# A change to a kernel

A Trainium2 kernel in raw Bass. Each change is traced through the code before it is run; then its result is given, and at the end why.

## The inputs

From the reference program:

~~~python
D_MODEL = 1024
BATCH = 1
SEQ = 512
DEPTH = 2
HEAD_DIM = 64
Q_BLOCK = 128
ROPE_THETA = 10000.0
NORM_EPS = 1e-6
A_HEADS = 4
A_V_DIM = 2 * HEAD_DIM
B_HEADS = 8
B_PATTERNS = ((128, 1), (512, 4), (2048, 16))
C_HEADS = 4
C_NOPE_DIM = 64
C_ROPE_DIM = 32
C_V_DIM = 128
C_Q_RANK = 384
C_KV_RANK = 256
D_HEADS = 4
D_HEAD_DIM = 128
MIX_WIDTH = A_HEADS * A_V_DIM + B_HEADS * HEAD_DIM
EVEN_WIDTHS = (A_HEADS * 2 * HEAD_DIM, A_HEADS * 2 * HEAD_DIM, A_HEADS * A_V_DIM,
               B_HEADS * HEAD_DIM, B_HEADS * HEAD_DIM, B_HEADS * HEAD_DIM)
ODD_WIDTHS = (C_Q_RANK, C_KV_RANK, C_ROPE_DIM,
              D_HEADS * D_HEAD_DIM, D_HEADS * D_HEAD_DIM, D_HEADS * D_HEAD_DIM)
EVEN_IN = 3072
ODD_IN = 2208
D_FF = 2816
CONV_WIDTH = 3
N_EVEN = (DEPTH + 1) // 2
N_ODD = DEPTH // 2
kernel_name = "hybrid_diff_dilated_mla_stickbreak_trunk"
_drawn_inputs = setup_inputs
def setup_inputs(seed: int = 0) -> dict:
    key = jax.random.key(seed)
    ks = iter(jax.random.split(key, 32))
    def dense(shape, fan_in):
        return jax.random.normal(next(ks), shape, jnp.float32) * (fan_in ** -0.5)
    def gain(shape):
        return 1.0 + 0.02 * jax.random.normal(next(ks), shape, jnp.float32)
    def small(shape, std):
        return std * jax.random.normal(next(ks), shape, jnp.float32)
    return {
        "x": jax.random.normal(next(ks), (BATCH, SEQ, D_MODEL), jnp.float32),
        "mix_norm_g": gain((DEPTH, D_MODEL)),
        "ffn_norm_g": gain((DEPTH, D_MODEL)),
        "final_norm_g": gain((D_MODEL,)),
        "ab_w_in": dense((N_EVEN, D_MODEL, EVEN_IN), D_MODEL),
        "a_lambda_q1": small((N_EVEN, HEAD_DIM), 0.1),
        "a_lambda_k1": small((N_EVEN, HEAD_DIM), 0.1),
        "a_lambda_q2": small((N_EVEN, HEAD_DIM), 0.1),
        "a_lambda_k2": small((N_EVEN, HEAD_DIM), 0.1),
        "a_subln_g": gain((N_EVEN, A_V_DIM)),
        "ab_w_out": dense((N_EVEN, MIX_WIDTH, D_MODEL), MIX_WIDTH),
        "cd_w_in": dense((N_ODD, D_MODEL, ODD_IN), D_MODEL),
        "c_q_norm_g": gain((N_ODD, C_Q_RANK)),
        "c_w_uq": dense((N_ODD, C_Q_RANK, C_HEADS * (C_NOPE_DIM + C_ROPE_DIM)), C_Q_RANK),
        "c_kv_norm_g": gain((N_ODD, C_KV_RANK)),
        "c_w_ukv": dense((N_ODD, C_KV_RANK, C_HEADS * (C_NOPE_DIM + C_V_DIM)), C_KV_RANK),
        "cd_w_out": dense((N_ODD, MIX_WIDTH, D_MODEL), MIX_WIDTH),
        "ffn_w_up": dense((DEPTH, D_MODEL, 2 * D_FF), D_MODEL),
        "ffn_conv_w": dense((DEPTH, CONV_WIDTH, D_FF), CONV_WIDTH),
        "ffn_conv_b": small((DEPTH, D_FF), 0.01),
        "ffn_w_down": dense((DEPTH, D_FF, D_MODEL), D_FF),
    }
def setup_inputs(seed=0):
    import zlib
    import numpy as np
    out = dict(_drawn_inputs(seed))
    spreads = {}
    factors = {'ffn_norm_g': 2.963,
     'final_norm_g': 2.995,
     'a_lambda_q1': 8.0,
     'a_subln_g': 4.072,
     'c_q_norm_g': 8.0,
     'c_kv_norm_g': 8.0,
     'ffn_conv_b': 8.0}
    for name, (base, spread) in spreads.items():
        noise = np.random.default_rng([zlib.crc32(name.encode()), seed]).standard_normal(out[name].shape)
        drawn = base * np.exp(spread * noise) if base else spread * noise
        out[name] = __import__('jax').numpy.asarray(drawn.astype(out[name].dtype))
    for name, factor in factors.items():
        out[name] = (out[name] * factor).astype(out[name].dtype)
    return out
~~~

## The kernel

This version passes the check below. Parts that the changes do not touch are left out, as marked.

~~~python
import math
from contextlib import ExitStack
import concourse.bass as bass
from concourse import mybir
SEQ, DM, DFF = 512, 1024, 2816
NT = SEQ // 128
KT = DM // 128
FT = DFF // 128
UNIT = 2048
LO_COLS = 512
IN_COLS = 4 * 384
EPS = 1e-6
# ... lines 13 to 20 left out
W_C = W_D23 + 2
W_UQ = W_C + 3
W_UKV = W_UQ + 1
W_OUT1 = W_UKV + 1
W_UP1 = W_OUT1 + 4
# ... lines 26 to 30 left out
def trunk_program(nc, x_in, weights, consts, masks, vectors, gains, out):
# ... lines 32 to 35 left out
    with ExitStack() as ctx:
# ... lines 37 to 103 left out
        q_split, k_high, k_low = (nc.alloc_sbuf_tensor_at(n, [128, 2, SEQ], f32r, offset=split_at + 4 * 2 * SEQ * j)
                                  for j, n in enumerate(("q_split", "k_high", "k_low")))
        ps = ctx.enter_context(nc.psum_tensor("ps", [128, 8, 512], f32))
# ... lines 107 to 110 left out
        w_hi_ready, w_lo_ready, mm_done = sem("w_hi_ready"), sem("w_lo_ready"), sem("mm_done")
# ... lines 112 to 128 left out
        act_hi, act_lo = [[sem(f"{n}{l}") for l in range(2)] for n in ("act_hi", "act_lo")]
        half_turned, half_hi, half_lo, early_added = sem("half_turned"), sem("half_hi"), sem("half_lo"), sem("early_added")
        d_k, latent_sum, dv_copied, c_copied, c_squared, c_turned, c_hi, c_lo, q_scaled, kv_scaled, c_roped = (
            sem(n) for n in ("d_k", "latent_sum", "dv_copied", "c_copied", "c_squared", "c_turned", "c_hi", "c_lo",
                             "q_scaled", "kv_scaled", "c_roped"))
        d_q, d_scores, d_soft, d_sp, d_arg, d_exp, d_turned, d_copied, d_pv, d_out = (
            sem(n) for n in ("d_q", "d_scores", "d_soft", "d_sp", "d_arg", "d_exp", "d_turned", "d_copied", "d_pv", "d_out"))
        front_added, front_squared, front_scaled, rstd_ready = (
            sem(n) for n in ("front_added", "front_squared", "front_scaled", "rstd_ready"))
        act_own, dve_own, pool_own = sem("act_own"), sem("dve_own"), sem("pool_own")
        block = ctx.enter_context(nc.Block())
        class Own:
            def __init__(self, eng, steps):
                self.eng, self.steps, self.n, self.shift = eng, steps, 0, 0
            def mark(self, ins):
                ins.then_inc(self.steps, 1)
                self.n += 1
                return self.n
            def wait(self, value):
                self.eng.wait_ge(self.steps, self.shift + value)
            def link(self, ins):
                self.wait(self.mark(ins))
            def loop(self, i, turns, marks):
                start, self.shift = self.n, i * marks
                def end():
                    assert self.n - start == marks, self.n - start
                    self.n, self.shift = start + turns * marks, 0
                return end
        def load_x(eng, t):
            eng.dma_start(x[:, t, :], x_in[0, t * 128:(t + 1) * 128, :]).then_inc(x_loaded[t], 16)
        def norm_base(k):
            return 4 * (k - 1)
        def unit(k):
            return k // 2, k % 2, 128 * (k // 2 + 1)
        X_STEPS, A_FREE, B_FREE = (4, 5, 7, 8), 6, 8
        FIRST_BANK = (6, 7, 2, 3)
        FIRST_TURN = (0, 2, 4, 0)
        BOTH = (0, 1)
        D_PROJECT = {0: (0, 5), 1: (5, 10), 2: (10, 15), 3: (15, 20), 4: (20, 24), 5: (24, 28), 6: (28, 32)}
        D_FILL = {7: (("q", 0, (0,)),), 8: (("q", 1, (0,)),), 9: (("q", 0, (1,)), ("q", 1, (1,))), 10: (("q", 2, BOTH),),
                  11: (("q", 3, BOTH),), 12: (("kv", 0, (0,)), ("kv", 1, (0,))), 13: (("kv", 0, (1,)), ("kv", 1, (1,))),
                  14: (("kv", 2, BOTH),), 15: (("kv", 3, BOTH),)}
        C_BANK = (0, 1, 4, 5, 2)
        UQ_BANK = (0, 1, 4, 5)
        UKV_BANK = (2, 6, 0, 4)
        O_BANK = (2, 3, 0, 1)
        def latents_ending(n):
            return [(kind, t) for kind, t, parts in D_FILL.get(n, ()) if 1 in parts]
        def d_unit(n):
            p, (i, m, w) = n // 8, unit(n % 8)
            return (p, i, m, w) if p == 0 else (p, 3 - i, m, 128 * (4 - i))
# ... lines 180 to 186 stand in the diff
        OUT_FILL = {0: 1, 2: 2, 3: 3, 4: 4, 5: 5, 7: 6}
        OUT_ADD = {0: 0, 1: 1, 3: 2, 4: 3, 5: 4, 6: 5, 8: 6}
        @block.sync
        def _(sp):
            def load(m, slot, used=UNIT):
                sp.dma_start(w_raw[:, slot, 0:used], weights[m, :, 0:used]).then_inc(w_loaded[slot], 16)
            sp.dma_start(cst[:, 0:C_CMUL], consts[:, 0:C_CMUL]).then_inc(ident_loaded, 16)
            sp.dma_start(w_raw[:, 0, 0:768], weights[0, :, 0:768]).then_inc(first_loaded, 16)
            sp.dma_start(w_raw[:, 0, 768:IN_COLS], weights[0, :, 768:IN_COLS]).then_inc(w_loaded[0], 16)
            load_x(sp, 1)
            load_x(sp, 2)
            load(1, 1, IN_COLS)
            load_x(sp, 3)
            sp.dma_start(cst[:, C_CMUL:], consts[:, C_CMUL:]).then_inc(cst_loaded, 16)
            sp.dma_start(vec[:, :], vectors).then_inc(vec_loaded, 16)
            sp.dma_start(masks_f32, masks).then_inc(mask_loaded, 16)
            with sp.Fori(1, n_tiles // 2) as j:
                for slot in range(2):
                    sp.wait_ge(w_lo_ready, 2 * j + slot - 1)
                    sp.dma_start(w_raw[:, slot, :].unsqueeze(1),
                                 weights[ds(2 * j + slot, 1), :, :].rearrange("m p n -> p m n"))\
                      .then_inc(w_loaded[slot], 16)
            if n_tiles % 2:
                sp.wait_ge(w_lo_ready, n_tiles - 2)
                load(n_tiles - 1, (n_tiles - 1) % 2)
            for t in range(NT):
                sp.wait_ge(front_scaled, t + 1)
                sp.wait_ge(src_ready, 4 * NT + t + 1)
                sp.dma_start(out[0, t * 128:(t + 1) * 128, :], final[:, t, :]).then_inc(out_stored, 16)
            sp.wait_ge(out_stored, 16 * NT)
        @block.gpsimd
        def _(pool):
            own = Own(pool, pool_own)
            def split_lo(m, slot, used=UNIT, step=LO_COLS):
                pool.wait_ge(w_hi_ready, m + 1)
                for c in range(0, used, step):
                    cols = slice(c, c + step)
                    ins = pool.tensor_tensor(w_lo[:, slot, cols], w_raw[:, slot, cols],
                                             w_hi[:, slot, cols].bitcast(f32), ALU.subtract)
                ins.then_inc(w_lo_ready, 1)
            def split_range(a, b):
                b = min(b, n_tiles)
                if a >= b:
                    return
                if a % 2:
                    split_lo(a, 1)
                    a += 1
                if b - a >= 2:
                    with pool.Fori(0, (b - a) // 2) as j:
                        for slot in range(2):
                            split_lo(2 * j + (a + slot), slot)
                if (b - a) % 2:
                    split_lo(b - 1, 0)
            def rope_tile(g, t):
                pool.wait_ge(part_sum, 4 * g + (t + 1))
                src = y[:, t, ds(384 * g, 256)].rearrange("p (m d) -> p m d", m=4)
                t1, t2 = (tmp[:, j, 256 * (t % 2):256 * (t % 2) + 256].rearrange("p (m d) -> p m d", m=4) for j in range(2))
                cos, sin = (tab[:, t, :].unsqueeze(1).broadcast_to([128, 4, 64]) for tab in (cos64, sin64))
                own.mark(pool.tensor_tensor(t1, src, cos, ALU.mult))
                own.mark(pool.tensor_tensor(t2[:, :, 0:32], src[:, :, 32:64], sin[:, :, 0:32], ALU.mult))
                own.link(pool.tensor_tensor(t2[:, :, 32:64], src[:, :, 0:32], sin[:, :, 32:64], ALU.mult))
                q_dst, k_dst = stage_q(t), stage_k(t)
                pool.tensor_tensor(q_dst, t1[:, 0:2, :], t2[:, 0:2, :], ALU.add).then_inc(rope_ready, 1)
                k1, k2 = (tt[:, 2:4, :].unsqueeze(2).broadcast_to([128, 2, 2, 64]) for tt in (t1, t2))
                pool.tensor_tensor(k_dst, k1, k2, ALU.add).then_inc(rope_ready, 1)
            pool.wait_ge(cst_loaded, 16)
            for t in range(2):
                rope_tile(0, t)
            with pool.Fori(1, 8) as g:
                end = own.loop(g - 1, 7, 12)
                pool.wait_ge(qk_turned, 3 * g)
                for t in range(NT):
                    pool.wait_ge(rope_ready, 8 * g + 2 * t - 2)
                    rope_tile(g, t)
                end()
# ... lines 262 to 268 stand in the diff
            t1 = c_tmp[:, 0, 0:128].rearrange("p (t d) -> p t d", t=NT).unsqueeze(2)
            t2 = c_tmp[:, 1, 0:128].rearrange("p (t d) -> p t d", t=NT).unsqueeze(2)
            c4, s4 = cos32.unsqueeze(2), sin32.unsqueeze(2)
            own.mark(pool.tensor_tensor(t1, kr4, c4, ALU.mult))
            own.mark(pool.tensor_tensor(t2[:, :, :, 0:16], kr4[:, :, :, 16:], s4[:, :, :, 0:16], ALU.mult))
            own.link(pool.tensor_tensor(t2[:, :, :, 16:], kr4[:, :, :, 0:16], s4[:, :, :, 16:], ALU.mult))
            own.link(pool.tensor_tensor(kr4, t1, t2, ALU.add))
            k4 = k_tok.rearrange("p t (h d) -> p t h d", h=4)
            pool.tensor_copy(k4[:, :, :, 64:96], kr4.broadcast_to([128, NT, 4, 32])).then_inc(c_roped, 1)
            for t in range(NT):
                pool.wait_ge(q_scaled, t + 1)
                q4 = q_tok[:, t, :].rearrange("p (h d) -> p h d", h=4)[:, :, 64:96]
                t1, t2 = (c_tmp[:, j, 128 * t:128 * t + 128].rearrange("p (h d) -> p h d", h=4) for j in range(2))
                c4, s4 = (tab[:, t, :].unsqueeze(1).broadcast_to([128, 4, 32]) for tab in (cos32, sin32))
                own.mark(pool.tensor_tensor(t1, q4, c4, ALU.mult))
                own.mark(pool.tensor_tensor(t2[:, :, 0:16], q4[:, :, 16:], s4[:, :, 0:16], ALU.mult))
                own.link(pool.tensor_tensor(t2[:, :, 16:], q4[:, :, 0:16], s4[:, :, 16:], ALU.mult))
                ins = pool.tensor_tensor(q4, t1, t2, ALU.add)
            ins.then_inc(c_roped, 1)
            split_range(W_OUT1, n_tiles)
        @block.scalar
        def _(sc):
            own = Own(sc, act_own)
            def split_hi(slot, fill, used=UNIT):
                sc.wait_ge(w_loaded[slot], 16 * fill)
                sc.activation(w_hi[:, slot, 0:used], w_raw[:, slot, 0:used], ACT.Copy).then_inc(w_hi_ready, 1)
            def split_piece(m, a, b, last):
                sc.wait_ge(w_loaded[m % 2], 16 * (m // 2 + 1))
                ins = sc.activation(w_hi[:, m % 2, a:b], w_raw[:, m % 2, a:b], ACT.Copy)
                if last:
                    ins.then_inc(w_hi_ready, 1)
            def split_after(n):
                if n + 2 < n_tiles:
                    sc.wait_ge(mm_done, 4 * (n + 1))
                    split_hi(n % 2, n // 2 + 2)
            def split_after_in_loop(i, n0):
                sc.wait_ge(mm_done, 8 * i + 4 * (n0 + 1))
                split_hi(n0 % 2, i + (n0 // 2 + 2))
            gains_asked = [0]
            def load_gain():
                g = gains_asked[0]
                sc.dma_start(gain[:, :], gains[:, g, :]).then_inc(gain_loaded, 16)
                gains_asked[0] += 1
            roots = [0]
            def root(a, b):
                sc.wait_ge(var_ready, roots[0] + 1)
                roots[0] += 1
                sc.activation(sd[:, a:b], var[:, a:b], ACT.Sqrt).then_inc(sd_ready, 1)
            def inverse_root(a, b):
                sc.wait_ge(var_ready, roots[0] + 1)
                roots[0] += 1
                own.link(sc.activation(sd[:, a:b], var[:, a:b], ACT.Ln))
# ... lines 321 to 363 left out
            def late_half(l):
                n0, place = (W_OUT1, 0) if l else (W_OUT0, 4)
# ... lines 366 to 465 left out
            def attention_c(h, g):
# ... lines 467 to 470 left out
                for k in range(9):
                    if k < 8:
                        exp_unit("C", g, k)
                    if EARLY_FILL[g].get(k - 1) == 3:
                        split_after(W_OUT1)
# ... lines 476 to 596 left out
            def turned_high(c):
                sc.wait_ge(c_turned, c + 1)
                sc.activation(hT_hi[:, c, :], ps[:, C_BANK[c], :], ACT.Copy, scale=vec[:, V_CG + c:V_CG + c + 1])\
                  .then_inc(c_hi, 1)
            for n in range(17):
# ... lines 602 to 634 left out
                if n == 15:
                    sc.wait_ge(mm_done, 4 * (W_C + 2))
                    split_piece(W_UQ, 0, 1152, True)
# ... lines 638 to 641 left out
            split_piece(W_UKV, 0, 1536, True)
# ... lines 643 to 645 left out
            split_after(W_UQ)
            for t in range(NT):
                half_high(8 + t + 1, O_BANK[t], 4, t)
            split_after(W_UKV)
# ... lines 650 to 653 left out
            norm(3, W_OUT1 + 2)
# ... lines 655 to 676 left out
        def _(ve):
# ... lines 678 to 701 left out
            def split_lo(m, slot, used=UNIT):
                ve.wait_ge(w_hi_ready, m + 1)
                ve.tensor_tensor(w_lo[:, slot, 0:used], w_raw[:, slot, 0:used], w_hi[:, slot, 0:used].bitcast(f32),
                                 ALU.subtract).then_inc(w_lo_ready, 1)
# ... lines 706 to 719 left out
            def scale_x(k, t, dst):
                if dst is xn and t >= 2:
                    ve.wait_ge(turned, 8 * turns[0] + 2 * (t - 1))
                ve.scalar_tensor_tensor(xn[:, t % 2, :] if dst is xn else dst[:, t, :], x[:, t, :],
# ... lines 724 to 784 left out
            def late_half(l):
                for t in range(NT):
                    if t == 3:
                        add_early(W_OUT1 if l else W_OUT0, 7)
# ... lines 789 to 829 left out
            def attention_a(g):
                split_lo(2 * g + 3, 1, IN_COLS)
# ... lines 832 to 834 left out
                split_lo(2 * g + 4, 0, IN_COLS)
# ... lines 836 to 853 left out
            def attention_b(g, more, between={}):
                for k in range(9):
# ... lines 856 to 872 left out
                    if k == 1:
                        split_lo(2 * g + 3, 1, IN_COLS if more else UNIT)
                    if k == 5 and more:
                        split_lo(2 * g + 4, 0, UNIT if more == "last" else IN_COLS)
# ... lines 877 to 885 left out
            def attention_c(h, g):
                for s in range(2):
                    ve.wait_ge(qk_turned, 24 + 4 * (g - 8) + 2 * s + 2)
                    ve.tensor_copy(qk[0:96, 2 + s, :], ps[0:96, 5 + 2 * s, :]).then_inc(kT_ready, 1)
                    if s == 0:
                        add_early(W_OUT1, 4 * (g - 8), 2)
                for k in range(11):
# ... lines 893 to 896 left out
                    f = EARLY_FILL[g].get(k)
                    if f is not None:
                        add_early(W_OUT1, f)
# ... lines 900 to 974 left out
            first_part_low(slice(768, IN_COLS), w_lo_ready)
# ... lines 976 to 981 left out
            split_lo(1, 1, IN_COLS)
# ... lines 983 to 997 left out
            split_lo(2, 0, IN_COLS)
# ... lines 999 to 1023 left out
            with ve.Fori(0, 4) as g:
                end = own.loop(g, 4, 12)
                attention_a(g)
                end()
            variance(0, 16, 1.0 / 128)
            def sub_norm(t, h):
                o = y[:, t, 384 * h:384 * h + 128]
                ins = ve.scalar_tensor_tensor(o, o, rstd[:, 4 * t + h:4 * t + h + 1], sub_gain[:, :], ALU.mult, ALU.mult)
                if h == 3:
                    ins.then_inc(src_ready, 1)
            def sub_norms(first, steps):
                return {k: lambda n=first + j: sub_norm(n // 4, n % 4) for j, k in enumerate(steps)}
            between = {4: {3: lambda: refine(0, 16), **sub_norms(0, range(4, 9))}, 5: sub_norms(5, range(9)),
                       6: sub_norms(14, range(2))}
            for g, more in ((4, "first"), (5, "next"), (6, "last"), (7, "")):
                attention_b(g, more, between.get(g, {}))
            late_half(0)
            norm(1, W_OUT0 + 2)
            mlp(0, W_UP0)
            norm(2, W_DQK - 2)
            def d_key(h):
                ve.wait_ge(mm_done, 4 * ((W_DQK, W_DQK + 1, W_D23, W_D23 + 1)[h]) + 4)
                ve.tensor_copy(dk[:, h, :], ps[:, (1, 3, 5, 5)[h], :]).then_inc(d_k, 1)
            for h in range(2):
                d_key(h)
            for t in range(NT):
                ve.wait_ge(mm_done, 4 * (W_DV + 1) + t + 1)
                ve.tensor_copy(dv[:, t, :], ps[:, 4 + t, :]).then_inc(dv_copied, 1)
            def copy_latent(what):
                j, t, a, b = c_fill(what)
                ve.wait_ge(latent_sum, j + 1)
                ve.tensor_copy(c_tok[:, t, a:b], ps[:, 4 + j % 2, 0:b - a]).then_inc(c_copied, 1)
            def copy_turned(n):
                p, i, m, w = d_unit(n)
                ve.wait_ge(d_turned, n + 1)
                if n >= 2:
                    ve.wait_ge(d_pv, n - 1)
                ve.tensor_copy(probsT[:, m, 0:w], ps[:, 2 + m, 0:w]).then_inc(d_copied, 1)
            def copy_out(n):
                p, i, m, w = d_unit(n)
                ve.wait_ge(d_pv, n + 2)
                ve.tensor_copy(o_D[:, i, 256 * p:256 * p + 256], ps[:, 6 + n // 2 % 2, 0:256]).then_inc(d_out, 1)
            def turned_low(c):
                ve.wait_ge(c_hi, c + 1)
                ve.scalar_tensor_tensor(hT_lo[:, c, :], ps[:, C_BANK[c], :], vec[:, V_CG + c:V_CG + c + 1],
                                        hT_hi[:, c, :].bitcast(f32), ALU.mult, ALU.subtract).then_inc(c_lo, 1)
            for n in range(16):
                p, i, m, w = d_unit(n)
                ve.wait_ge(d_soft, n + 1)
                sp_ = d_sums[:, m, 0:w]
                ve.scalar_tensor_tensor(sp_, ps[:, m, 0:w], 0.0, tmp[:, m, 0:w], ALU.max, ALU.add).then_inc(d_sp, 1)
# ... lines 1075 to 1082 stand in the diff
                    copy_turned(n - 2)
                if n >= 5 and n % 2:
                    copy_out(n - 5)
                if n == 12:
                    ve.wait_ge(c_squared, 4)
# ... lines 1088 to 1094 stand in the diff
            copy_turned(15)
            copy_out(12)
            ve.wait_ge(c_squared, 8)
            variance(4, 8, 1.0 / 256)
            for c in range(3, 5):
                turned_low(c)
            copy_out(14)
            for t in range(NT):
                ve.wait_ge(mm_done, 4 * (W_C + 2) + 2 * t + 2)
                ve.tensor_scalar(q_tok[:, t, :], ps[:, UQ_BANK[t], 0:384], rstd[:, t:t + 1], None, ALU.mult)\
                  .then_inc(q_scaled, 1)
                if t == 0:
                    refine(4, 8)
            for t in range(NT):
                ve.wait_ge(mm_done, 4 * W_UKV + t + 1)
                kv = ps[:, UKV_BANK[t]:UKV_BANK[t] + 2, 0:384].rearrange("p c (h d) -> p c h d", h=2)
                ve.tensor_scalar(k_tok[:, t, :].rearrange("p (c h d) -> p c h d", c=2, h=2)[:, :, :, 0:64],
                                 kv[:, :, :, 0:64], rstd[:, 4 + t:5 + t], None, ALU.mult)
                ve.tensor_scalar(v_tok[:, t, :].rearrange("p (c h d) -> p c h d", c=2, h=2),
                                 kv[:, :, :, 64:192], rstd[:, 4 + t:5 + t], None, ALU.mult).then_inc(kv_scaled, 1)
            for t in range(NT):
                half_low(8 + t + 1, O_BANK[t], 4, t)
            for g in (8, 9):
                attention_c(g - 8, g)
            late_half(1)
            norm(3, W_OUT1 + 2)
            mlp(1, W_UP1)
            ve.wait_ge(gain_loaded, 16 * 4)
            for t in range(NT):
                ve.wait_ge(front_added, t + 1)
                own.mark(ve.tensor_tensor(final[:, t, 0:512], x[:, t, 0:512], gain[:, 0:512], ALU.mult))
            ve.wait_ge(front_squared, 4)
            own.link(ve.tensor_scalar(var[:, 4:8], ss[:, 4:8], 1.0 / DM, EPS, ALU.mult, ALU.add))
            def scale_back(t):
                ve.scalar_tensor_tensor(final[:, t, 512:1024], x[:, t, 512:1024], rstd[:, t:t + 1], gain[:, 512:1024],
                                        ALU.mult, ALU.mult).then_inc(src_ready, 1)
            for t in range(NT):
                add_to_x(W_ALL - 2, t)
                if t >= 1:
                    scale_back(t - 1)
                at = slice(t, t + 1)
                ve.wait_ge(ss_ready, 4 * 4 + t + 1)
                ve.scalar_tensor_tensor(var[:, at], ss[:, at], 1.0 / DM, var[:, 4 + t:5 + t], ALU.mult, ALU.add)\
                  .then_inc(var_ready, 1)
                roots[0] += 1
                ve.wait_ge(sd_ready, roots[0])
                own.link(ve.reciprocal(rstd[:, at], sd[:, at]))
                own.link(ve.tensor_tensor(rs_a[:, at], rstd[:, at], rstd[:, at], ALU.mult))
                own.link(ve.scalar_tensor_tensor(rs_a[:, at], rs_a[:, at], -0.5, var[:, at], ALU.mult, ALU.mult))
                ve.scalar_tensor_tensor(rstd[:, at], rs_a[:, at], 1.5, rstd[:, at], ALU.add, ALU.mult)\
                  .then_inc(rstd_ready, 1)
# ... lines 1146 to 1148 left out
        def _(pe):
            PASSES = ((hT_hi, w_hi), (hT_hi, w_lo), (hT_lo, w_hi))
# ... lines 1151 to 1153 left out
            def turn_tile(t, source, ready, bank=None):
                bank = 2 * t if bank is None else bank
# ... lines 1156 to 1171 left out
            def last_two(n, a_part, b_part, b_ready=None, a_bank=4, a_ready=None):
                for step in ("A0", "A1", "A2", "B0", "B1", "A3", "x0", "B2", "x1", "B3"):
# ... lines 1174 to 1182 left out
                    if step == "A0":
                        pe.wait_ge(w_lo_ready, n + 1)
# ... lines 1185 to 1189 left out
                    for k, m in products:
                        if step == "B0" and (k, m) == (0, 1):
                            pe.wait_ge(w_lo_ready, n + 2)
                        h, w = PASSES[m]
# ... lines 1194 to 1200 left out
            def first_tile(tile):
                slot = tile % 2
                pe.wait_ge(w_hi_ready, tile + 1)
                for half, s in ((0, 0), (0, 1), (1, 0), (1, 1)):
# ... lines 1205 to 1212 left out
                    for k, m in products:
                        if half == 0 and s == 0 and (k, m) == (0, 1):
                            pe.wait_ge(w_lo_ready, tile + 1)
# ... lines 1216 to 1219 left out
                        h, w = PASSES[m]
# ... lines 1221 to 1230 left out
            def tokens_tile(slot, first, last, k0, nk, width, banks, before=None, offset=0, inc=1):
                for t in range(NT):
                    if before:
                        before(t)
                    for k in range(nk):
                        for n, (h, w) in enumerate(PASSES):
# ... lines 1237 to 1241 left out
            def channels(slot, s, bank, pitch=256):
                for k in range(KT):
                    for n, (h, w) in enumerate(PASSES):
# ... lines 1245 to 1270 left out
            def early_product(l, n0, place, f, bank=None):
                c, t = f // 4, f % 4
                if t == 0:
                    pe.wait_ge(w_lo_ready, n0 + c + 1)
                if l == 0:
                    pe.wait_ge(half_lo, 3 if f == 0 else 4)
                else:
                    pe.wait_ge(half_lo, 8 + min(f + 1, 4))
                if f >= 2 and bank is None:
                    pe.wait_ge(early_added, 8 * l + f - 1)
                for k in range(4):
                    for m, (h_, w_) in enumerate(PASSES):
                        ins = pe.matmul(ps[:, bank or 4 + f % 2, :], h_[:, place + k, t * 128:(t + 1) * 128],
                                        w_[:, (n0 + c) % 2, k * 512:(k + 1) * 512], start=k == 0 and m == 0,
                                        stop=k == 3 and m == 2)
                ins.then_inc(mm_done, 1)
            def project_late(l):
                n0, place, last_group = (W_OUT1, 0, 9) if l else (W_OUT0, 4, 7)
                for t in range(NT):
                    if t == 3:
                        early_product(l, n0, 0 if l == 0 else 4, 7)
# ... lines 1292 to 1296 left out
            def turn_qk(g, at_once=False, tiles=range(NT)):
                for t in tiles:
                    pe.wait_ge(rope_ready, 8 * g + (8 if at_once else 2 * t + 2))
                    for j, bank in enumerate((2, 0, 1)):
# ... lines 1301 to 1303 left out
            def part_product(g, u, bank, passes, first, last):
                half, t = u // 4, u % 4
                for k in range(4):
                    for n in passes:
                        h_, w_ = PASSES[n]
# ... lines 1309 to 1313 left out
            def part(g, u):
                if u % 4 == 0:
                    pe.wait_ge(w_lo_ready, 2 * g + (u // 4 + 1))
# ... lines 1317 to 1389 left out
                part(g + 1, 6)
                turn_pair(g, 1)
                scores("A", g, 5)
                part(g + 1, 7)
                pair_values(g, 1)
                scores("A", g, 6)
                scores("A", g, 7)
                turn_pair(g, 2)
                part(g + 2, 0)
                pair_values(g, 2)
                pe.wait_ge(exp_ready, 8 * g + 8)
                turn_qk(g + 1)
                turn_pair(g, 3)
                part(g + 2, 1)
                pair_values(g, 3)
            def attention_b(g, more):
                for k in range(10):
                    if k < 8:
                        scores("B", g, k)
                    if k == 9 and more:
                        turn_qk(g + 1)
                    if more and k in NEXT_PART:
                        part(g + 1, NEXT_PART[k])
                    if more == "last" and k == 7:
                        early_turn(0, 0)
                        early_turn(0, 1)
                    elif more and k == 7:
                        part(g + 2, PART_AFTER[k])
                    if not more and k in OUT_FILL:
                        early_product(0, W_OUT0, 0, OUT_FILL[k])
                    if 1 <= k <= 8:
                        turn_probs("B", g, k - 1)
                    if k >= 2:
                        values("B", g, k - 2)
                    if more == "last" and k == 8:
                        early_turn(0, 2)
                        early_turn(0, 3)
                if more == "last":
                    early_product(0, W_OUT0, 0, 0)
                elif more:
                    part(g + 2, PART_AFTER[9])
            def turn_heads(g, s):
                h = g - 8
                if g == 9:
                    if s == 0:
                        pe.wait_ge(early_added, 8 + 4)
                    else:
                        pe.wait_ge(o_ready, 4 * g)
                for src, bank in ((q_tok, 4 + 2 * s), (k_tok, 5 + 2 * s)):
                    for t in range(NT):
                        ins = pe.transpose(ps[0:96, bank, t * 128:(t + 1) * 128],
                                           src[:, t, (2 * h + s) * 96:(2 * h + s + 1) * 96], ident)
# ... lines 1442 to 1447 stand in the diff
                        pe.wait_ge(kT_ready, 2 * (g - 8) + m + 1)
                        if k >= 2:
                            pe.wait_ge(exp_ready, 8 * g + k - 1)
                        elif g == 8:
                            pe.wait_ge(half_lo, 8 + 3 + k)
                        pe.matmul(ps[:, m, 0:w], qk[0:96, m, i * 128:(i + 1) * 128], qk[0:96, 2 + m, 0:w],
                                  start=True, stop=False)
                        pe.matmul(ps[:, m, w - 128:w], ident_bf[:, :], mask_bf[:, M_CAUSAL:M_CAUSAL + 128],
# ... lines 1456 to 1463 stand in the diff
                    if k >= 2:
                        values("C", g, k - 2)
                if g == 8:
                    early_product(1, W_OUT1, 4, 4, 2)
                    turn_heads(9, 1)
            def mlp(l, n0):
                def pair(i, first=False):
                    for half in range(2):
                        if first and half == 0:
                            first_tile(n0)
                            continue
                        pe.wait_ge(w_lo_ready, 2 * i + (n0 + half + 1))
                        for s in range(2):
                            if half:
                                pe.wait_ge(val_bank_free[l], 2 * i + s + 1)
                            channels(half, s, ps[:, 2 * half + s:2 * half + s + 1, :])
                    pe.wait_ge(conv_done[l], 2 * i + 2)
                pair(0, first=True)
                with pe.Fori(1, FT // 2) as i:
                    pair(i)
                n1 = n0 + FT
                def down_tile(slot, parts, last, wait_w, wait_lo, beside=False):
                    pe.wait_ge(w_lo_ready, wait_w)
                    pe.wait_ge(act_lo[l], wait_lo)
                    for c, units, first, stop, incs in parts:
                        for t in range(NT):
                            if beside and t == 2:
                                pe.wait_ge(val_bank_free[l], 2 + FT)
                            for u in units:
                                for n, (h, w) in enumerate(PASSES):
                                    if beside:
                                        a = first_lo[:, u, :] if n == 2 else first_hi[:, u, :]
                                    else:
                                        a = h[:, 4 * slot + u, :]
                                    ins = pe.matmul(ps[:, 4 * c + t, :], a[:, t * 128:(t + 1) * 128],
                                                    w[:, slot, u * 512:(u + 1) * 512],
                                                    start=first and u == units[0] and n == 0,
                                                    stop=stop and u == units[-1] and n == 2)
                            if incs[t]:
                                ins.then_inc(mm_done, incs[t])
                every, four = (1, 1, 1, 1), (0, 1, 2, 3)
                down_tile(0, [(0, four, True, False, every)], False, n1 + 1, 4, beside=True)
                with pe.Fori(0, 2) as i:
                    for b in range(2):
                        down_tile(1 - b, [(0, four, False, False, every)], False,
                                  2 * i + (n1 + b + 2), 8 * i + 4 * (b + 2))
                down_tile(1, [(0, (0, 1), False, True, (0, 0, 0, 2)), (1, (2, 3), True, False, (0, 0, 0, 2))],
                          False, n1 + 6, 24)
                for j in (6, 7, 8):
                    down_tile(j % 2, [(1, four, False, False, every)], False, n1 + j + 1, 4 * (j + 1))
                pe.wait_ge(act_lo[l], 40)
# ... lines 1515 to 1520 left out
            def group_0(t, half, passes=(0, 1, 2), units=range(4), inc=0):
                for n in passes:
                    pe.wait_ge(turn_lo if n == 2 else turn_hi, 2 * t + half + 1)
                    h_, w_ = PASSES[n]
# ... lines 1525 to 1548 left out
            pe.wait_ge(w_lo_ready, 1)
# ... lines 1550 to 1558 left out
            pe.wait_ge(w_lo_ready, 2)
# ... lines 1560 to 1566 left out
            pe.wait_ge(w_lo_ready, 3)
# ... lines 1568 to 1573 left out
            for g, more in ((4, "first"), (5, "next"), (6, "last"), (7, "")):
                attention_b(g, more)
            project_late(0)
            mlp(0, W_UP0)
            first_tile(W_DQK)
            pe.wait_ge(w_lo_ready, W_DQK + 2)
            for s in range(2):
                channels((W_DQK + 1) % 2, s, ps[:, 2 + s:3 + s, :])
            for half in range(2):
                pe.wait_ge(w_lo_ready, W_DV + half + 1)
                tokens_tile((W_DV + half) % 2, half == 0, half == 1, 4 * half, 4, 512, range(4, 8))
            def d_project(a, b):
                for step in range(a, b):
                    block, k = step // 8, step % 8
                    tile = W_D23 + block // 2
                    if k == 0:
                        if block % 2 == 0:
                            pe.wait_ge(w_lo_ready, tile + 1)
                        pe.wait_ge((dv_copied, dv_copied, d_q, d_k)[block], (1, 2, 3, 3)[block])
                    col = 256 * k + 128 * (block % 2)
                    for n, (h, w) in enumerate(PASSES):
                        ins = pe.matmul(ps[:, 4 + block % 2:5 + block % 2, :], w[:, tile % 2, col:col + 128], h[:, k:k + 1, :],
                                        start=k == 0 and n == 0, stop=k == KT - 1 and n == 2)
                    if k == KT - 1:
                        ins.then_inc(mm_done, 2)
            def latent(what, parts):
                j, t, a, b = c_fill(what)
                width, n = b - a, W_C + (j >= 4)
                cut = 5 if j < 4 else 3
                for part in parts:
                    if t == 0:
                        pe.wait_ge(w_lo_ready, n + part + 1)
                    if part == 0 and j >= 2:
                        pe.wait_ge(c_copied, j - 1)
                    if part == 0 and j < 2:
                        pe.wait_ge((d_q, d_k)[j], 4)
                    for k in ((range(cut), range(cut, KT))[part]):
                        col = width * (k - cut * part) + (3 * 384 if j >= 4 and part == 0 else 0)
                        for m, (h, w) in enumerate(PASSES):
                            ins = pe.matmul(ps[:, 4 + j % 2, 0:width], h[:, k, t * 128:(t + 1) * 128],
                                            w[:, (n + part) % 2, col:col + width],
                                            start=k == 0 and m == 0, stop=k == KT - 1 and m == 2)
                    ins.then_inc((mm_done, latent_sum)[part], 1)
            def turn_latent(c):
                pe.wait_ge(c_copied, (4, 4, 7, 8, 8)[c])
                if c == 4:
                    pe.wait_ge(d_copied, 15)
                elif c < 2:
                    pe.wait_ge(d_arg, 15 + c)
                for t in range(NT):
                    ins = pe.transpose(ps[:, C_BANK[c], t * 128:(t + 1) * 128], c_tok[:, t, c * 128:(c + 1) * 128], ident)
# ... lines 1625 to 1636 stand in the diff
                ins.then_inc(mm_done, 2)
            def up_kv(t):
                if t == 0:
                    pe.wait_ge(w_lo_ready, W_UKV + 1)
                    pe.wait_ge(c_lo, 5)
                    pe.wait_ge(d_copied, 16)
                elif t == 1:
                    pe.wait_ge(d_out, 8)
                else:
                    pe.wait_ge(q_scaled, (2, 4)[t - 2])
                for c in range(2):
                    for k in range(2):
                        for m, (h, w) in enumerate(PASSES):
                            ins = pe.matmul(ps[:, UKV_BANK[t] + c, 0:384], h[:, 3 + k, t * 128:(t + 1) * 128],
                                            w[:, W_UKV % 2, k * 768 + 384 * c:k * 768 + 384 * c + 384],
                                            start=k == 0 and m == 0, stop=k == 1 and m == 2)
                ins.then_inc(mm_done, 1)
            def d_turn(n):
                p, i, m, w = d_unit(n)
                pe.wait_ge(d_exp, n + 1)
                if n >= 2:
                    pe.wait_ge(d_copied, n - 1)
                for b in range(i + 1):
                    ins = pe.transpose(ps[:, 2 + m, b * 128:(b + 1) * 128], probs[:, m, b * 128:(b + 1) * 128], ident)
                ins.then_inc(d_turned, 1)
            def d_values(n):
                p, i, m, w = d_unit(n)
                if n == 0:
                    pe.wait_ge(dv_copied, NT)
                pe.wait_ge(d_copied, n + 1)
                if m == 0 and n >= 4:
                    pe.wait_ge(d_out, (n - 2) // 2)
                for b in range(i + 1):
                    ins = pe.matmul(ps[:, 6 + n // 2 % 2, 128 * m:128 * m + 128], probsT[:, m, b * 128:(b + 1) * 128],
                                    dv[:, b, 256 * p + 128 * m:256 * p + 128 * m + 128], start=b == 0, stop=b == i)
                ins.then_inc(d_pv, 1)
            for n in range(16):
                p, i, m, w = d_unit(n)
                if n % 8 < 2:
                    pe.wait_ge(d_q, 2 * p + m + 1)
                    pe.wait_ge(d_k, 2 * p + m + 1)
                if n >= 2:
                    pe.wait_ge(d_arg, n - 1)
                pe.matmul(ps[:, m, 0:w], qk[:, 2 * p + m, i * 128:(i + 1) * 128], dk[:, 2 * p + m, 0:w],
                          start=True, stop=False)
                pe.matmul(ps[:, m, w - 128:w], ident_bf[:, :], mask_bf[:, M_STRICT:M_STRICT + 128],
                          start=False, stop=True).then_inc(d_scores, 1)
                if n in D_PROJECT:
                    d_project(*D_PROJECT[n])
                for kind, t, parts in D_FILL.get(n, ()):
                    latent((kind, t), parts)
# ... lines 1688 to 1711 left out
            early_product(1, W_OUT1, 4, 0, 2)
# ... lines 1713 to 1808 left out
~~~

## The check

Each version is built for the chip and then run in the instruction-level simulator with its race detector on. The run must end, and the outputs must be finite and agree with the reference within bounds. A version can fail by a data race, a semaphore race, a deadlock, NaN or inf, wrong values, a read of memory that it has not written, or a refusal by the build. The simulator fills memory that was never written with NaN and refuses most reads of bytes that still belong to an earlier tile.

## Change 1, to the kernel above

~~~diff
--- before.py
+++ after.py
@@ -180,7 +180,7 @@
         def c_fill(what):
             kind, t = what
             return (t, t, 0, 384) if kind == "q" else (4 + t, t, 384, 672)
-        EARLY_FILL = {8: {2: 1, 4: 2, 7: 3}, 9: {3: 5, 6: 6}}
+        EARLY_FILL = {8: {1: 1, 2: 2, 7: 3}, 9: {1: 5, 7: 6}}
         NEXT_PART = {0: 2, 2: 3, 3: 4, 4: 5, 5: 6, 6: 7}
         PART_AFTER = {7: 0, 9: 1}
         MIX_BANK = (2, 3, 3, 3)
@@ -262,7 +262,7 @@
             pool.wait_ge(w_lo_ready, W_OUT0 + 2)
             split_range(W_OUT0 + 2, W_C + 2)
             split_lo(W_C + 2, (W_C + 2) % 2, 1440, 480)
-            pool.wait_ge(w_lo_ready, W_UKV)
+            split_lo(W_UQ, W_UQ % 2, 1152, 384)
             split_lo(W_UKV, W_UKV % 2, 1536)
             pool.wait_ge(c_copied, 8)
             kr4 = kr.unsqueeze(2)
@@ -1075,8 +1075,8 @@
                 ve.wait_ge(d_sp, n + 1)
                 own.link(ve.tensor_tensor_scan(sp_[:, ::-1], sp_[:, ::-1], sp_[:, ::-1], 0.0, ALU.add, ALU.max))
                 ve.tensor_tensor(sp_, ps[:, m, 0:w], sp_, ALU.subtract).then_inc(d_arg, 1)
-                if n in (4, 7):
-                    d_key(2 + n // 7)
+                if n in (3, 6):
+                    d_key(1 + n // 3)
                 for what in latents_ending(n):
                     copy_latent(what)
                 if n >= 2:
@@ -1088,7 +1088,6 @@
                     variance(0, 4, 1.0 / 384)
                 if n == 14:
                     refine(0, 4)
-            split_lo(W_UQ, W_UQ % 2, 1152)
             copy_turned(14)
             for c in range(3):
                 turned_low(c)
@@ -1442,6 +1441,9 @@
                     ins.then_inc(qk_turned, 1)
             def attention_c(h, g):
                 for k in range(10):
+                    f = EARLY_FILL[g].get(k)
+                    if k == 1:
+                        early_product(1, W_OUT1, 4, f)
                     if k < 8:
                         i, m, w = unit(k)
                         pe.wait_ge(qT_ready, 2 * (g - 8) + m + 1)
@@ -1456,8 +1458,7 @@
                                   start=False, stop=True).then_inc(scores_ready, 1)
                     if k == 9 and g == 8:
                         turn_heads(9, 0)
-                    f = EARLY_FILL[g].get(k)
-                    if f is not None:
+                    if f is not None and k > 1:
                         early_product(1, W_OUT1, 4, f)
                     if 1 <= k <= 8:
                         turn_probs("C", g, k - 1)
@@ -1625,12 +1626,15 @@
                 ins.then_inc(c_turned, 1)
             def up_q(t):
                 if t == 0:
-                    pe.wait_ge(w_lo_ready, W_UQ + 1)
-                    pe.wait_ge(c_lo, 3)
+                    pe.wait_ge(c_hi, 3)
                 if t == 3:
                     pe.wait_ge(c_lo, 4)
-                for k in range(3):
-                    for m, (h, w) in enumerate(PASSES):
+                for m, (h, w) in enumerate(PASSES):
+                    if t == 0 and m == 1:
+                        pe.wait_ge(w_lo_ready, W_UQ + 1)
+                    if t == 0 and m == 2:
+                        pe.wait_ge(c_lo, 3)
+                    for k in range(3):
                         ins = pe.matmul(ps[:, UQ_BANK[t], 0:384], h[:, k, t * 128:(t + 1) * 128],
                                         w[:, W_UQ % 2, k * 384:k * 384 + 384],
                                         start=k == 0 and m == 0, stop=k == 2 and m == 2)
~~~

### Trace

1. The diff, hunk by hunk.
   - `EARLY_FILL`: f=1 moves from k=2 to k=1, f=2 from k=4 to k=2, f=5 from k=3 to k=1, f=6 from k=6 to k=7. It is used by PE, VectorE and ScalarE.
   - Pool: the wait on `w_lo_ready` ≥ W_UKV becomes the split of tile W_UQ itself.
   - VectorE: `d_key(2)` and `d_key(3)` move to n=3 and n=6. These touch `dk`, bank 5 and `d_k`.
   - VectorE: its own `split_lo(W_UQ, ...)` and that call's wait on `w_hi_ready` go.
   - PE `attention_c`: the early product of k=1 goes before the scores.
   - PE `up_q`: the pass loop becomes the outer one. At t=0 the first wait is now `c_hi` 3, with `w_lo_ready` and `c_lo` 3 waited on inside the passes. It touches bank 0, `hT_hi`, `hT_lo`, `w_hi` and `w_lo`.

2. Early fill, g=8. Product f uses bank `bank or 4 + f % 2`, so f=1 writes bank 5 at the top of k=1. Does bank 5 still hold the transposed keys of `turn_heads(8, 0)`? The k=0 scores waited on `kT_ready` ≥ 1, which is the VectorE copy out of bank 5. They also waited on `qT_ready` ≥ 1, which covers bank 4. At k=0 the wait `half_lo` ≥ 11 exceeds the 10 that f=1 needs. At k=2, f=2 writes bank 4 and waits on `early_added` ≥ 9, which is the f=0 addition that VectorE makes before its k loop. At k=7, f=3 waits for 10, the addition of f=1, which reads bank 5. Banks and counts agree.

3. Early fill, g=9. `turn_heads(9, 0)` waits for `early_added` 12. At k=1, f=5 writes bank 5 after the k=0 wait on `kT_ready` ≥ 3, and its own wait of 12 is met. At k=7, f=6 waits for 13, the f=4 addition made at `s == 0`. The late f=7 waits for 14, the f=5 addition. ScalarE tests `EARLY_FILL[g].get(k - 1) == 3`, which is still k=8 at g=8. `mm_done` is still raised in the order f=0 to 7. Can VectorE wait too early? At its k=1 the product sits at the top of PE's k=1. At k=2 the product stands where f=1 stood before. No cycle shows in the printed lines; lines 893 to 896 are left out.

4. The key copies. `1 + n // 3` gives 2 at n=3 and 3 at n=6, so the heads are right. `d_key(2)` needs block 1, whose last step is 15, the first step of `D_PROJECT[3]`. Block 2 starts at step 16 on bank 4 and waits on `d_q` 3, not on this copy. `d_key(3)` needs step 31, the last of `D_PROJECT[6]`. Block 3 starts at step 24 (n=5) and waits on `d_k` 3, now signalled at n=3. PE at n=3 needs `d_arg` 2 and at n=6 needs `d_arg` 5, both issued before the respective copy. Same-iteration waiting of VectorE on PE's fill already appears with `copy_latent`. The latent in bank 5 still waits on `d_k` 4. This place holds.

5. The Pool split of W_UQ. 1152 = 3 × 384, so the slices cover exactly columns 0 to 1151. `W_C + 2` leaves `w_lo_ready` at W_C+3 = W_UQ, this split raises it to W_UQ+1 = W_UKV, and the next follows on the same engine. One engine now makes all three increments. Could the write hit `w_lo` of tile W_C+1 in the same slot while PE reads it? The split waits on `w_hi_ready` ≥ W_UQ+1. ScalarE signals this after `mm_done` ≥ 4*(W_C+2), which comes with part 0 of the eighth latent. By then every use of tile W_C+1 is complete, because matmuls complete in program order. Operands are SBUF only, legal on Pool.

6. What VectorE loses is the wait on `w_hi_ready`. Its next work is `copy_turned(14)`, which waits on `d_turned` 15, and then `turned_low(0..2)`, each waiting on `c_hi`. None of them reads the weight buffers, and `copy_latent` at n=15 has already waited on `latent_sum` 8, which follows PE's last latent reads of the `hT_lo` that `turned_low` overwrites, so nothing there leaned on the lost wait.

7. `up_q`, the weights. Pass 0 at t=0 reads `w_hi` of W_UQ with no wait on a weight semaphore. Does `c_hi` 3 cover it? ScalarE writes this piece at n=15; where it calls `turned_high` is left out. If the calls follow the split, as the n=15 timing suggests, FIFO order on ScalarE covers the bytes. Pass 1 waits for `w_lo`, pass 2 for `c_lo` 3 before reading `hT_lo`. With passes outside, start is still only the first matmul and stop the last, with one uninterrupted group, so the sum is the same.

8. `up_q`, the output. `UQ_BANK[0]` is 0 and `C_BANK[0]` is 0. `turn_latent(0)` put transposed data in `ps[:, 0, :]`. Two engines read it: ScalarE in `turned_high(0)`, then VectorE in `turned_low(0)`, whose input is `ps[:, C_BANK[c], :]` and whose signal is `c_lo`. The old `pe.wait_ge(c_lo, 3)` held the first write of bank 0 until VectorE had read banks 0, 1 and 4. Now the matmul with `start=k == 0 and m == 0` writes `ps[:, 0, 0:384]` after only `c_hi` ≥ 3. That count says ScalarE has finished; it says nothing about VectorE's read. The new `c_lo` wait comes at m=2, after six matmuls into the bank.

9. Can another PE wait supply the order? `turn_latent(4)` waits on `d_copied` 15, which is `copy_turned(14)`. VectorE issues that just before `turned_low(0)`, so it does not help. `turn_latent(3)` needs `c_copied` 8, earlier still. `w_lo_ready` used to be signalled by VectorE itself; now it comes from Pool, and after pass 0 at that. Only `d_copied` 16 follows all three low copies on VectorE. `d_values(15)` and `up_kv(0)` wait for it. Whether `d_values(15)` precedes `up_q(0)` lies in lines 1688 to 1711, left out. The explicit `c_lo` 3 in the old `up_q` would have been needless in that order, though `up_kv(0)` shows that needless waits do occur.

10. The consequence if unordered: the Trainium skill's PSUM page states that a TensorE write and a VectorE read in one bank and quadrant together raise `PSUM_COLLISION`. Here they even share bytes. The race detector would report the pair before any wrong latent reaches the output.

11. Weighing: steps 2 to 6 show sound counts and banks. The pass-0 weight read rests on ScalarE order. The serious place is the write of bank 0 by `up_q(0)` against VectorE's `turned_low(0)`, where the removed wait was the only printed ordering. An unseen earlier wait on `d_copied` 16 could still save it. The forecast is a data race on PSUM bank 0.

Verdict before the run: it fails with a data race (chance of passing: 30 in 100).

### Result

The version failed with a data race.

~~~text
PsumBankConflict: PSUM bank conflict (core 0): PE WRITE(ps) and the earlier DVE READ(ps) both use PSUM bank 0, partitions 0-31, and nothing orders them: the earlier instruction is DVE instruction #635 and engine PE is only synchronized with DVE instructions through #634.
Prior Instruction I-2804 : DVE TensorScalarPtr wait:S[c_hi]>=1 out=[dt.float32r@hT_lo_set:[[4096, 128], [1, 512]]] in=[dt.float32@ps_set:[[4096, 128], [1, 512]], dt.float32@vec_set+560:[[565, 128], [1, 1]], dt.float32@hT_hi_set:[[4096, 128], [1, 512]]] op0=AluOpType.mult reverse0=False op1=AluOpType.subtract reverse1=False apply_transpose=False is_tensor_scalar_addr=False is_scalar_tensor_tensor=True is_tensor_tensor_scan=False negate_second_output=False  update:S[c_lo]++1
Current Instruction I-6294 :  PE Matmult wait:S[c_hi]>=3 out=[dt.float32@ps_set:[[4096, 128], [1, 384]]] in=[dt.float32r@w_hi_set:[[4096, 128], [1, 384]], dt.float32r@hT_hi_set:[[4096, 128], [1, 128]]] start_tensor_calc=True stop_tensor_calc=False tile_size=(128, 128) tile_position=(0, 0) 
~~~

## Why change 1 failed

Another version passed the same check. Against the failing version:

~~~diff
--- before.py
+++ after.py
@@ -1627,6 +1627,7 @@
             def up_q(t):
                 if t == 0:
                     pe.wait_ge(c_hi, 3)
+                    pe.wait_ge(c_lo, 1)
                 if t == 3:
                     pe.wait_ge(c_lo, 4)
                 for m, (h, w) in enumerate(PASSES):
~~~

The fault lies in `up_q(0)`. Its pass loop now runs outermost, and its first wait is `pe.wait_ge(c_hi, 3)`. Bank 0 is `UQ_BANK[0]` and also `C_BANK[0]`. ScalarE's `turned_high(0)` reads the transposed latent there, then VectorE's `turned_low(0)` reads the same bank and increments `c_lo`. A `c_hi` of 3 proves only ScalarE's reads. The first matmul writes `ps[:, 0, 0:384]`, while `pe.wait_ge(c_lo, 3)` comes only before pass 2, after six matmuls.

The message names this pair: I-2804, which waits `c_hi`>=1 and updates `c_lo`, and I-6294, which waits `c_hi`>=3. PE knows DVE through #634, likely `copy_turned(14)`, whose `d_copied` 15 `turn_latent(4)` awaits; the read is #635.

In the passing kernel `pe.wait_ge(c_lo, 3)` stood before every matmul. The repair's `pe.wait_ge(c_lo, 1)` orders bank 0's read before the write. Bank 1 is first written at t=1, after `c_lo` 3, so this is a cure.

The deciding rule, from the message and the Trainium skill's PSUM page, is that two engines may not access one bank and quadrant unordered. A chip would be harmed too, if the two overlap: a collision error and wrong read data, or a latent already overwritten. Not run on a chip.

The trace in hindsight. Step 8 decided it, by setting the `c_hi` wait against VectorE's later read of bank 0. One statement is false: step 9, "Only `d_copied` 16 follows all three low copies on VectorE". `copy_out(12)` and `copy_out(14)`, which raise `d_out` to 7 and 8, also follow them, as do the `q_scaled` increments. The finding stands. The doubt in step 9, whether `d_values(15)` precedes `up_q(0)` in left-out lines, is settled: PE is synchronized with DVE only through #634, so no such wait came first. Step 7 rested on the left-out place of the `turned_high` calls; the later pass supports it but the report does not name it.

To carry over. When a wait is moved later inside a reordered matmul group, check whether it also protected the output bank from another engine's last read. A semaphore for one reader of a PSUM bank does not cover a second reader that reads only after the first has signalled.
